# A change to a kernel

A Trainium2 kernel in raw Bass. Each change is traced through the code before it is run; then its result is given, and at the end why.

## The inputs

From the reference program:

~~~python
D_MODEL = 1024
BATCH = 1
SEQ = 256
DEPTH = 2
CHUNK = 64
NORM_EPS = 1e-6
ROPE_BASE = 10000.0
RET_HEADS = 4
RET_DK = 128
RET_DV = 128
RET_QK_W = RET_HEADS * RET_DK
RET_W = RET_HEADS * RET_DV
RET_GN_EPS = 1e-5
RWKV_HEAD = 64
RWKV_HEADS = 8
RWKV_W = RWKV_HEADS * RWKV_HEAD
RWKV_DECAY_LORA = 64
RWKV_AAA_LORA = 64
RWKV_GATE_LORA = 160
RWKV_GN_EPS = 64e-5
RWKV_SPLITS = (RWKV_W, 2 * RWKV_W, 3 * RWKV_W, 3 * RWKV_W + RWKV_DECAY_LORA, 3 * RWKV_W + RWKV_DECAY_LORA + RWKV_AAA_LORA)
RWKV_COLS = 3 * RWKV_W + RWKV_DECAY_LORA + RWKV_AAA_LORA + RWKV_GATE_LORA
MLA_HEADS = 8
MLA_Q_LORA = 256
MLA_KV_LORA = 128
MLA_NOPE = 64
MLA_ROPE = 32
MLA_V = 64
MLA_W = MLA_HEADS * MLA_V
Q_BLOCK = 128
N_BRANCH = 3
BRANCH_W = 512
IN_SIZES = (RET_QK_W, RET_QK_W, RET_W, RET_W, RWKV_COLS, MLA_Q_LORA, MLA_KV_LORA + MLA_ROPE, N_BRANCH * D_MODEL)
IN_SPLITS = tuple(np.cumsum(IN_SIZES)[:-1].tolist())
IN_COLS = sum(IN_SIZES)
D_FF = 2816
N_EXPERTS = 8
TOP_K = 2
~~~

The reference program's inputs, by name, type and shape:

~~~text
x: float32 [1, 256, 1024]
positions: int32 [1, 256]
attn_norm: float32 [2, 1024]
w_in: float32 [2, 1024, 7360]
rwkv_mu: float32 [2, 1824]
rwkv_w0: float32 [2, 512]
rwkv_w2: float32 [2, 64, 512]
rwkv_a0: float32 [2, 512]
rwkv_a2: float32 [2, 64, 512]
rwkv_g2: float32 [2, 160, 512]
rwkv_k_k: float32 [2, 512]
rwkv_k_a: float32 [2, 512]
rwkv_r_k: float32 [2, 8, 64]
rwkv_lnx_w: float32 [2, 512]
mla_q_norm: float32 [2, 256]
mla_w_qb: float32 [2, 256, 768]
mla_kv_norm: float32 [2, 128]
mla_w_kvb: float32 [2, 128, 1024]
w_branch: float32 [2, 3, 512, 1024]
w_o: float32 [2, 1024, 1024]
ffn_norm: float32 [2, 1024]
ffn_w_gate: float32 [1, 1024, 2816]
ffn_w_up: float32 [1, 1024, 2816]
ffn_w_down: float32 [1, 2816, 1024]
moe_router: float32 [1, 1024, 8]
moe_w_gate: float32 [1, 8, 1024, 3584]
moe_w_up: float32 [1, 8, 1024, 3584]
moe_w_down: float32 [1, 8, 3584, 1024]
final_norm: float32 [1024]
~~~

## The kernel

This version passes the check below. Parts that the changes do not touch are left out, as marked.

~~~python
import numpy as np
import concourse.bass as bass
from concourse import mybir
F32 = mybir.dt.float32
I32 = mybir.dt.int32
ALU = mybir.AluOpType
ACT = mybir.ActivationFunctionType
AX = mybir.AxisListType
P = 128
SEQ, D, DEPTH, CHUNK = 256, 1024, 2, 64
T = SEQ // P
KD = D // P
# ... lines 13 to 22 left out
BANKS = 8
# ... lines 24 to 30 left out
CAP = (64, 96)
GROUPS = (2, 3)
GROUP = 32
SEL = CAP[0] + CAP[1]
C_RET, C_RWKV, C_MLA, C_GATE = 0, 2048, 2048 + RWCOLS, 2048 + RWCOLS + MLAC
def constants():
# ... lines 37 to 65 left out
    c["slots"] = np.tile(np.arange(1, max(CAP) + 1, dtype=np.float64), (P, 1))
    c["order"] = np.tile(np.array([1e6] + list(range(1, NE))), (P, 1))
    c["rank"] = np.tile(np.array([j // 2 if j % 2 else (NE // 2 - 1 + j // 2 if j else NE - 1) for j in range(NE)]), (P, 1))
    c["base"] = np.tile(np.array([SEL * (j // 2) + CAP[0] * (j % 2) - 1 for j in range(NE)]), (P, 1))
    c["caps"] = np.tile(np.array([CAP[j % 2] for j in range(NE)]), (P, 1))
# ... lines 71 to 74 left out
    c["earlier"] = np.tile((np.arange(NE)[None, :] < np.arange(NE)[:, None]).reshape(1, -1), (P, 1))
# ... lines 76 to 85 left out
for _n, _v in enumerate(VECTORS[1:]):
# ... lines 87 to 108 left out
IN_PANELS = [(C_RWKV + 1536, LORA), (C_RWKV, 512), (C_RWKV + 512, 512), (C_RWKV + 1024, 512),
# ... lines 110 to 112 left out
def layer_jobs(l):
    A, V = "act", "vec"
    out = [(f"nT{t}{u}", V) for t in range(T) for u in range(2)]
    out += [(f"in{j}_{t}", A) for j in range(8) for t in range(T)]
# ... lines 117 to 164 left out
JOB_AT = {n: i for i, (n, _) in enumerate(JOBS)}
def place_jobs():
    bank_of, before, last = {}, {}, {b: -1 for b in range(BANKS)}
    for k, (name, _) in enumerate(JOBS):
# ... lines 169 to 173 left out
        b = min(allowed, key=lambda i: last[i])
        bank_of[name], before[name] = b, last[b]
        last[b] = k
    return bank_of, before
BANK_OF, BEFORE = place_jobs()
PANELS = panels()
PAIRS = NE // 2
FURTHER = 6
ITEMS = NE + FURTHER
HALVES = 42
UNITS = 21
SLOTS = 9
ROUNDS = 4
STRAIGHT = 2
# ... lines 188 to 194 stand in the diff
    return sum(e == eng for _, e in JOBS[:k + 1])
def slot_tables():
    opening, steady = [n % SLOTS for n in range(2 * UNITS)], []
    often = seldom = 0
    for n in range(2 * UNITS):
        if n * 2 % 7 < 2:
            steady.append(6 + seldom % 3)
            seldom += 1
        else:
            steady.append(often % 6)
            often += 1
    name = {i: opening[2 * UNITS - SLOTS + n] for n, i in enumerate(dict.fromkeys(steady))}
# ... lines 207 to 224 left out
class Own:
    def __init__(self, eng, name, step_sem, freed_sem):
        self.eng, self.name, self.step_sem, self.freed_sem = eng, name, step_sem, freed_sem
        self.count, self.last = {}, None
    def step(self, ins, sem=None):
# ... lines 230 to 232 left out
        self.last = (sem, self.count[id(sem)])
# ... lines 234 to 237 left out
    def settle(self):
        self.eng.wait_ge(*self.last)
class Signals:
    def __init__(self, nc):
# ... lines 242 to 280 left out
        self.vec_step = new("vec_step")
# ... lines 282 to 322 left out
        self.ey_stored = new("ey_stored")
# ... lines 324 to 337 left out
        self.ey_ready = new("ey_ready")
# ... lines 339 to 341 left out
        self.act_last_ready = new("act_last_ready")
        self.vec_last_ready = new("vec_last_ready")
# ... lines 344 to 348 left out
def build(nc, x, positions, all_gains, w_in, rwkv_mu, rwkv_w0, rwkv_w2, rwkv_a0, rwkv_a2, rwkv_g2, rwkv_k_k,
# ... lines 350 to 402 left out
    B = at[0]
# ... lines 404 to 412 left out
    mkT = [sb(f"mkT{g}", [P, 4, SEQ], where=w) for g, w in enumerate((B + 8192, B + 24576))]
# ... lines 414 to 436 left out
    sigs = [sb(f"sig{n}", [P, 2, T, 512], where=w) for n, w in enumerate((E, E + 8192, ec_at))]
# ... lines 438 to 444 left out
    k_hi = [sb(f"k_hi{n}", [P, QUARTER], F32R, where=w) for n, w in enumerate(
# ... lines 446 to 449 left out
    g_hi = [sb(f"g_hi{n}", [P, QUARTER], F32R, where=w) for n, w in enumerate(
# ... lines 451 to 462 left out
    slots = [sb(f"slot{i}", [P, 2 * HALF], where=w) for i, w in enumerate(slot_at)]
# ... lines 464 to 466 left out
    ey = sb("ey", [P, 768], where=B + 47360)
    selT = sb("selT", [P, 2, SEQ], where=B + 50432)
    assert 40960 + (KD + T) * SEL * 4 == 47360
    ehT_at = ec_at + 16384
    ehT = sb("ehT", [P, 28, max(CAP)], where=ehT_at)
# ... lines 472 to 494 left out
    wide_router = sb("wide_router", [P, KD, GROUP], where=hn_at)
# ... lines 496 to 500 left out
    ey_rows = nc.dram_tensor("ey_rows", [EY_ROWS, D], F32, kind="Internal").ap()
# ... lines 502 to 517 left out
    psum = nc.alloc_psum_tensor("bank", [P, BANKS * 512], F32)
    banks = [psum[:, 512 * i:512 * i + 512] for i in range(BANKS)]
    TURN = 6 * 512
# ... lines 521 to 527 left out
    def product(eng, job):
        eng.wait_ge(s.product_ready, JOB_AT[job] + 1)
        return banks[BANK_OF[job]]
    def read_out(eng, job):
        k = JOB_AT[job]
        eng.wait_ge(freed[JOBS[k][1]], freed_count(k, JOBS[k][1]))
    def used_up(n):
        kind, l, j, _ = PANELS[n]
# ... lines 536 to 541 left out
    FIRST_FFN = next(m for m, p in enumerate(PANELS) if p[0] == "ffn_gate")
# ... lines 543 to 549 left out
    def in_half_used(eng, l, q):
        if q % 2:
            eng.wait_ge(s.product_ready, JOB_AT[f"in{q // 2}_1.{l}"] + 1)
        else:
            eng.wait_ge(s.i_half_used, NIN // 2 * l + q // 2 + 1)
    def ffn_half_used(eng, q):
        if q < 24 and q % 2:
            eng.wait_ge(s.product_ready, JOB_AT[f"f{'gu'[q // 2 % 2]}{q // 4}1.0"] + 1)
        else:
            eng.wait_ge(s.f_half_used, q // 2 + 1 if q < 24 else q - 24 + 13)
    def g_quarter(l, n, ring=ring):
        return ring[:, PANELS.index(("gate", l, n // 4, 1)) % RING, QUARTER * (n % 4):QUARTER * (n % 4) + QUARTER]
    def g_quarter_used(eng, l, n):
        if n % 4 == 3:
            eng.wait_ge(s.product_ready, JOB_AT[f"gt{n // 4 * 2 + 1}.{l}"] + 1)
        else:
            eng.wait_ge(s.g_used, QUARTERS // 4 * 3 * l + n // 4 * 3 + n % 4 + 1)
    def g_panel_loaded(eng, l, n):
        if n % 4 == 0:
            m = PANELS.index(("gate", l, n // 4, 1))
            eng.wait_ge(slot_loaded[m % RING], panel_loaded(m))
# ... lines 571 to 575 left out
    def kind_of(j, last):
        return 1 - j if last else j
    def done_halves(eng, pair, j, n):
        eng.wait_ge(s.half_done, pair * (2 * HALVES) + (HALVES * j + n))
    def glu_bank(j, r):
        return 1536 * ((j + r) % 2)
    def by_group(a, r):
        return a.rearrange("p (g n) -> p g n", n=256 if r < 3 else P)
    def glu_cols(j, k, r):
        n = 256 if r < 3 else P
        at_, width = glu_bank(j, r), GROUPS[k] * n
        both = psum[:, at_:at_ + 2 * width].rearrange("p (g u n) -> p g u n", u=2, n=n)
# ... lines 588 to 595 stand in the diff
        return w.rearrange("(p c) n -> p c n", p=P)
    def factor(m, t):
        return stat[:, 0, T * m + t:T * m + t + 1]
    blk = nc.Block()
    block = blk.__enter__()
    @block.sync
    def _(sp):
        sp.dma_start(cst[:, 0:P], const[:, 0:P]).then_inc(s.ident_loaded, 16)
        sp.dma_start(h[:, 0, :], x[0, 0:P, :]).then_inc(x_loaded[0], 16)
        def unit(e, j, u, opening, part=slice(0, 2 * HALF), sem=None):
            i = slot_of(opening, UNITS * j + u)
            src = moe_units[e, u:u + 1].rearrange("o q (p n) -> p (o q n)", p=P)
            sp.dma_start(slots[i][:, part], src[:, part]).then_inc(sem or unit_loaded[i], 16)
        def first_free(u):
            if u == 0:
                sp.wait_ge(s.product_ready, JOB_AT["br111.1"] + 1)
            elif u == 4:
                sp.wait_ge(s.merged_done, 2 * 2 * T)
            elif u == 5:
                read_out(sp, "gT11.1")
            elif u in (6, 7):
                sp.wait_ge(*used_up(NPAN - 8 + u))
            elif u == 8:
                sp.wait_ge(s.product_ready, JOB_AT["router.1"] + 1)
        for n, (kind, l, j, _) in enumerate(PANELS):
            if n == NPAN - 1:
                sp.wait_ge(s.rwkv_done, 2 * T)
                unit(slice(0, 1), 0, 0, True, slice(0, HALF), s.first_half_loaded)
            if n == RING:
                sp.dma_start(cst[:, P:], const[:, P:]).then_inc(s.const_loaded, 16)
            if n >= RING:
                sp.wait_ge(*used_up(n - RING))
            if n == PANELS.index(("gate", 0, 3, 1)):
                sp.dma_start(ey_rows[ALWAYS_STORED:EY_ROWS, :], zeros[:, :]).then_inc(s.ey_stored, 16)
            slot = ring[:, n % RING, :]
            sem = slot_loaded[n % RING]
            def cols(w, c0, width):
                k = w.shape[0] // P
                dst = slot[:, 0:k * width].rearrange("p (c n) -> p c n", c=k)
                sp.dma_start(dst, rows(w)[:, :, c0:c0 + width]).then_inc(sem, 16)
            if n < 2:
                c0, width = IN_PANELS[j]
                for part, loaded in ((slice(0, 4), s.early_loaded[n]), (slice(4, KD), sem)):
                    sp.dma_start(slot[:, part.start * width:part.stop * width].rearrange("p (c n) -> p c n", c=4),
                                 rows(w_in[l])[:, part, c0:c0 + width]).then_inc(loaded, 16)
                    if n == 0 and part.start == 0:
                        sp.dma_start(h[:, 1, :], x[0, P:2 * P, :]).then_inc(x_loaded[1], 16)
# ... lines 643 to 646 left out
            elif kind == "lora":
                sp.dma_start(slot[0:64, 0:512], rwkv_w2[l]).then_inc(sem, 16)
                sp.dma_start(slot[64:128, 0:512], rwkv_a2[l]).then_inc(sem, 16)
                sp.dma_start(slot[:, 512:1024], rwkv_g2[l, 0:128, :]).then_inc(sem, 16)
                sp.dma_start(slot[0:32, 1024:1536], rwkv_g2[l, 128:160, :]).then_inc(sem, 16)
            elif kind == "mla":
                sp.dma_start(slot[:, 0:1536].rearrange("p (c n) -> p c n", c=2), rows(mla_w_qb[l])).then_inc(sem, 16)
                sp.dma_start(slot[:, 1536:2560], mla_w_kvb[l]).then_inc(sem, 16)
            elif kind == "branch":
                cols(w_branch[l, j], 0, D)
            elif kind == "o" and j:
                for part, loaded in ((slice(0, 4), s.o_half_loaded), (slice(4, KD), sem)):
                    sp.dma_start(slot[:, part.start * 512:part.stop * 512].rearrange("p (c n) -> p c n", c=4),
                                 rows(w_o[l])[:, part, 512:1024]).then_inc(loaded, 16)
# ... lines 661 to 668 left out
        for u in range(UNITS):
            if u == SLOTS:
                sp.wait_ge(s.ey_stored, 16)
            if u < SLOTS:
                first_free(u)
            else:
                sp.wait_ge(s.half_done, freed_by(True, u))
            unit(slice(0, 1), 0, u, True, slice(0 if u else HALF, 2 * HALF))
        sp.wait_ge(s.pairs_ready, 1)
        sp.wait_ge(s.items_ready, 1)
        sp_last = sp.value_load(pairs_of[0:1, 0:1], min_val=PAIRS - 1, max_val=ITEMS // 2 - 1)
        def item_units(e, pair, j, opening, stored, last=False):
            for u in range(UNITS):
                sp.wait_ge(s.half_done, pair * (2 * HALVES) + freed_by(opening, UNITS * j + u))
                if last and u == UNITS - 1:
                    unit(bass.ds(e, 1), j, u, opening, slice(0, HALF))
                    unit(bass.ds(e, 1), j, u, opening, slice(HALF, 2 * HALF), s.last_half_loaded)
                else:
# ... lines 687 to 700 stand in the diff
        item_units(item_id(1), 0, 1, True, (0, 0))
        with sp.Fori(0, middle) as n:
            item_units(item_id(n * 2 + 2), n + 1, 0, False, (n * SEL + CAP[0], 1))
            item_units(item_id(n * 2 + 3), n + 1, 1, False, (n * SEL + SEL, 0))
        item_units(item_id(middle * 2 + 3), middle + 1, 0, False, (middle * SEL + CAP[0], 1))
        item_units(item_id(sp_last * 2), sp_last, 1, False, (sp_last * SEL + CAP[0], 1), True)
        for t in range(T):
            for u in range(2):
                cols = slice(512 * u, 512 * u + 512)
                sp.wait_ge(s.fin_ready, 2 * t + u + 1)
                sp.dma_start(out[0, t * P:(t + 1) * P, cols], fin[:, t, cols]).then_inc(s.out_stored, 16)
        sp.wait_ge(s.out_stored, 16 * 2 * T)
    @block.gpsimd
    def _(pool):
# ... lines 715 to 781 left out
        pool.wait_ge(s.product_ready, JOB_AT["yT11.1"] + 1)
        pool.wait_ge(s.router_loaded, 16)
        G.tensor_tensor(wide_router[:].rearrange("p c n -> p (c n)"), cst[:, 0:KD * GROUP], cst[:, 0:KD * GROUP], ALU.subtract)\
            .then_inc(s.router_wide, 1)
        for p in range(4):
            part = slice(GROUP * p, GROUP * p + GROUP)
            pool.wait_ge(s.router_wide, p + 1)
            G.tensor_copy(fold[part, :], cst[part, GROUP * p:GROUP * p + NE]).then_inc(s.router_wide, 1)
        pool.wait_ge(s.router_wide, 5)
        G.tensor_copy(wide_router[:, :, 0:NE], router[:]).then_inc(s.router_wide, 1)
        pool.wait_ge(s.pairs_ready, 1)
        last_pair = pool.value_load(pairs_of[0:1, 0:1], min_val=PAIRS - 1, max_val=ITEMS // 2 - 1)
# ... lines 794 to 800 stand in the diff
        pool.wait_ge(s.index_ready, 1)
        G.tensor_copy(place_of[:], placed).then_inc(s.index_ready, 1)
        pool.wait_ge(s.index_ready, 2)
        for j in range(2):
            for t in range(T):
                pool.indirect_dma_start(back[j][:, t, :], None, ey_rows[:, :], bass.IndirectOffsetOnAxis(
                    ap=place_of[:, T * j + t:T * j + t + 1], axis=0)).then_inc(s.back_loaded, 16)
    @block.scalar
    def _(act):
        own = Own(act, "act", s.act_step, s.freed_act)
        A = nc.scalar
# ... lines 812 to 817 left out
        def copy_out(job, dst, cols=None, rows_=P, scale=1.0):
            b = product(act, job)
            src = b[0:rows_, 0:cols or 512]
            if len(dst.shape) == 3:
                src = src.rearrange("p (a b) -> p a b", a=dst.shape[1])
            own.free(A.activation(dst, src, ACT.Copy, scale=scale), job)
        act.dma_start(gain_cols[:], all_gains).then_inc(s.gain_loaded, 16)
        act.wait_ge(s.ident_loaded, 16)
        own.step(A.activation(den[:, 0, 0:1], C("ident", 0, 1), ACT.Copy))
        for l in range(DEPTH):
            if l:
                act.wait_ge(s.gain_loaded, 16)
            def in_hi(q):
                src, width = in_half(l, q)
# ... lines 832 to 840 left out
                own.step(A.activation(i_hi[:, (q + 1) % 4, 0:width], src, ACT.Copy), s.i_hi_ready)
# ... lines 842 to 844 left out
            for t in range(T):
# ... lines 846 to 848 left out
                for u in range(2):
                    four, tok = slice(4 * u, 4 * u + 4), slice(t * P, (t + 1) * P)
                    read_out(act, f"nT{t}{u}.{l}")
                    own.step(A.activation(ix_hi[:, four, tok], hnT[:, four, tok], ACT.Copy), s.i_x_hi_ready)
# ... lines 853 to 858 left out
            for j, (c0, width) in enumerate(IN_PANELS):
# ... lines 860 to 864 left out
                for t in range(T):
                    if j < 4:
                        o = 1536 if j == 0 else 512 * (j - 1)
                        dst = pr[:, t, o:o + width]
                    elif j < 8:
                        dst = raw[:, j - 4, t, :]
                    else:
                        dst = qa[:, t, :]
                    copy_out(f"in{j}_{t}.{l}", dst, width, scale=factor(2 * l, t))
# ... lines 874 to 894 left out
                if j == 7:
                    own.settle()
                    own.step(A.activation(raw[:, 3, :, :], raw[:, 3, :, :], ACT.Silu), s.silu_g_ready)
                    for t in range(T):
                        b = product(act, f"loT{t}.{l}")
                        own.step(A.activation(loT[:, t, 0:256], b[:, 0:256], ACT.Copy))
                        own.free(A.activation(loT[0:32, t, 256:384], b[0:32, 256:384], ACT.Copy), f"loT{t}.{l}")
# ... lines 902 to 911 left out
            own.step(A.activation(gx_hi[:], hnT[:], ACT.Copy), s.gx_hi_ready)
# ... lines 913 to 918 left out
            for t in range(T):
                b = product(act, f"cT{t}.{l}")
                for i in range(3):
                    ins = A.activation(cT[:, i, t * P:(t + 1) * P], b[:, i * P:(i + 1) * P], ACT.Copy,
# ... lines 923 to 928 left out
            def g_high(n):
# ... lines 930 to 934 left out
                own.step(A.activation(g_hi[G_PLACE[n]][:], g_quarter(l, n), ACT.Copy), s.act_g_hi_ready)
# ... lines 936 to 941 left out
            for t in range(T):
                for u in range(2):
                    b = product(act, f"mk{t}{u}.{l}")
                    kv = b[:].rearrange("p (h e) -> p h e", h=4)
                    own.step(A.activation(mk[:, t, 4 * u:4 * u + 4, 0:64], kv[:, :, 0:64], ACT.Copy))
                    own.free(A.activation(mv[:, t, 4 * u:4 * u + 4, :], kv[:, :, 64:128], ACT.Copy),
# ... lines 948 to 967 left out
            for u in range(4):
                copy_out(f"mT0{u}.{l}", mqT[0:QK, 2 * u:2 * u + 2, :], rows_=QK)
            for u in range(4):
                copy_out(f"mT1{u}.{l}", mkT[u // 2][0:QK, 2 * (u % 2):2 * (u % 2) + 2, :], rows_=QK)
# ... lines 972 to 985 left out
            def gn_root(m, c0):
                act.wait_ge(s.gn_var_ready, 3 * l + m + 1)
                own.step(A.activation(stat[:, 4, c0:c0 + 8], stat[:, 4, c0:c0 + 8], ACT.Sqrt), s.gn_root_ready)
            def turned_tile(t):
                b, tok = product(act, f"yT1{t}.{l}"), slice(t * P, (t + 1) * P)
                turned = b[:].rearrange("p (c n) -> p c n", c=4)
                if t:
                    own.step(A.activation(yT1_hi[:, :, tok], turned, ACT.Copy), s.last_y_hi_ready)
                else:
                    own.step(A.activation(yT1_hi[:, :, tok], turned, ACT.Copy))
                    own.free(A.activation(tmp[:, 1, :], b[:], ACT.Copy), f"yT1{t}.{l}")
# ... lines 997 to 999 left out
            def merged_high(t):
                own.settle()
                for u in range(2):
                    part = slice(4 * u, 4 * u + 4), slice(t * P, (t + 1) * P)
                    own.step(A.activation(gT_hi[:, part[0], part[1]], gT[:, part[0], part[1]], ACT.Copy),
                             s.k_x_hi_ready)
            def k_high(n):
                src, m = k_quarter(l, n)
# ... lines 1008 to 1011 left out
                own.step(A.activation(k_hi_of(l, n)[:], src, ACT.Copy), s.k_hi_ready)
# ... lines 1013 to 1061 left out
            def ffn_high(q):
                src, width = ffn_half(q)
# ... lines 1064 to 1068 left out
                own.step(A.activation(f_hi[:, q % 4, 0:width], src, ACT.Copy), s.f_hi_ready)
# ... lines 1070 to 1072 left out
            for t in range(T):
                read_out(act, f"o1{t}.{l}")
                norm_squares(2 * l + 1, t)
                if l:
                    norm_root(2 * l + 1, t)
                    if t:
                        b = product(act, "rp0.1")
                        own.free(A.activation(lT[:, 0, :], b[:, 0:P], ACT.Copy), "rp0.1")
                for u in range(2 if l == 0 else 0):
                    four, tok = slice(4 * u, 4 * u + 4), slice(t * P, (t + 1) * P)
                    read_out(act, f"fT{t}{u}.0")
                    own.step(A.activation(fx_hi[:, four, tok], fxT[:, four, tok], ACT.Copy), s.f_x_hi_ready)
            if l == 0:
                for q in range(2, 36):
# ... lines 1087 to 1103 left out
                    if q % 4 == 1 and 9 <= q <= 29:
                        j = (q - 9) // 4
                        k = FFN_COLS[j] // P
                        for t in range(T):
                            b = product(act, f"hT{j}{t}.0")
                            own.step(A.activation(hmT_hi[:, 4 * j:4 * j + k, t * P:(t + 1) * P],
                                                  b[:, 0:k * P].rearrange("p (c n) -> p c n", c=k), ACT.Copy),
# ... lines 1111 to 1113 left out
        def gathered_out(k):
            act.wait_ge(s.gathered, 2 * k + 1)
            o = CAP[0] * k
            for c in range(4):
                A.activation(xg[:, c, o:o + CAP[k]], psum[:, TURN + P * c:TURN + P * c + CAP[k]], ACT.Copy,
                             scale=gains[:, 1, 1, c:c + 1]).then_inc(s.act_xg_ready, 1)
        def pair_out(pair):
            act.wait_ge(s.gathered, pair * 3 + 5)
            for c in range(3):
                A.activation(xg[:, c, :], psum[:, SEL * c:SEL * c + SEL], ACT.Copy,
                             scale=gains[:, 1, 1, c:c + 1]).then_inc(s.act_xg_ready, 1)
        A.activation(den[:, 0, 0:1], C("ident", 0, 1), ACT.Silu).then_inc(s.ey_ready, 1)
        gathered_out(0)
        def turn_of_two(pair, first, last):
            for j in range(2):
                k = kind_of(j, last)
                for r in range(ROUNDS):
                    gate_, _, width = glu_cols(j, k, r)
                    done_halves(act, pair, j, round_end(r))
                    glus(act, pair, 4 * j + r)
                    A.activation(by_group(esg[:, 0:width], r), gate_, ACT.Silu).then_inc(s.silu_ready, 1)
                if j and last:
                    act.wait_ge(s.sel_turned, 1)
                    A.activation(selT[:].rearrange("p g n -> p (g n)"), psum[:, 0:2 * SEQ], ACT.Copy)\
                        .then_inc(s.selT_ready, 1)
                elif j:
                    pair_out(pair)
# ... lines 1141 to 1154 stand in the diff
        with act.Fori(1, last_pair) as pair:
            turn_of_two(pair, False, False)
        turn_of_two(last_pair, False, True)
        A.activation(den[:, 0, 0:1], C("ident", 0, 1), ACT.Sqrt)
        for t in range(T):
            for u in range(2):
                act.wait_ge(s.h_added, 2 * t + u + 1)
                part = t, slice(512 * u, 512 * u + 512)
                own.step(A.activation(hn[:, part[0], part[1]], h[:, part[0], part[1]], ACT.Square, scale=D ** -0.5,
                                      accum_out=stat[:, 7, t:t + 1] if u else factor(4, t)), s.half_sum_ready)
        for t in range(T):
            norm_root(4, t)
    @block.tensor
    def _(pe):
        M, TR = nc.tensor.matmul, nc.tensor.transpose
        ident = C("ident")
        used = [0]
        def bank(job):
# ... lines 1173 to 1176 left out
            return banks[BANK_OF[job]]
# ... lines 1178 to 1190 left out
        def transpose_rows(job, src, t, u, blocks=False):
            b = bank(job)
            for i in range(4):
                n = 4 * u + i
                cols = slice(n * P, n * P + P) if blocks else slice(n, D, KD)
                ins = TR(b[:, i * P:(i + 1) * P], src[:, t, cols], ident)
            done(ins)
        def transpose_tile(job, src, t, u, step):
            b = bank(job)
            for i in range(4):
                ins = TR(b[:, i * P:(i + 1) * P], src[:, t, 4 * u + i::step], ident)
            done(ins)
        def project(job, lhs, slot, k, width, t, c0=0, row=None):
            b = bank(job)
            w = slot[:, 0:k * (row or width)].rearrange("p (c n) -> p c n", c=k)
            for c in range(k):
                ins = M(b[:, 0:width], lhs[:, c, t * P:(t + 1) * P], w[:, c, c0:c0 + width], start=c == 0,
                        stop=c == k - 1)
            done(ins)
        def three(dst, x, hi, lo, c, t, cols, start, stop):
            tok = slice(t * P, (t + 1) * P)
            for n, (a, v) in enumerate(((x[0], hi), (x[0], lo), (x[1], hi))):
                ins = M(dst, a[:, c, tok], v[:, cols], start=start and n == 0, stop=stop and n == 2,
                        skip_group_check=True)
            return ins
        def keep_on(dst, n):
            for _ in range(n):
                M(dst[:, 0:128], ident, ident, start=True, stop=True)
        pe.wait_ge(s.ident_loaded, 16)
        keep_on(bank("nT00.0"), 5)
        for l in range(DEPTH):
            for t in range(T):
# ... lines 1223 to 1228 left out
                if l == 0:
                    keep_on(banks[BANK_OF["in0_0.0"]], (4, 2)[t])
            for j, (_, width) in enumerate(IN_PANELS):
# ... lines 1232 to 1239 left out
                bs = [bank(f"in{j}_{t}.{l}") for t in range(T)]
                order = [(r, t) for t in range(T) for r in range(2)] if j == 0 else \
                    [(r, t) for r in range(2) for t in range(T)]
                for r, t in order:
                    q = 2 * j + r
                    lo, _ = in_half(l, q, ring_lo)
# ... lines 1246 to 1313 left out
            def gate_units(a, b_):
                for m in range(a, b_):
# ... lines 1316 to 1324 left out
                    dst = banks[BANK_OF[f"gt{n // 4 * 2 + t}.{l}"]]
                    ins = three(dst[:], (gx_hi, gx_lo), g_hi[G_PLACE[n]], g_quarter(l, n, ring_lo), x, t,
# ... lines 1327 to 1334 left out
            for q, src in enumerate((mq, mk)):
                if q:
                    pe.wait_ge(s.mla_key_ready, T * (l + 1))
                for u in range(4):
                    b = bank(f"mT{q}{u}.{l}")
                    for i in range(2):
                        for t in range(T):
                            ins = TR(b[0:QK, 256 * i + 128 * t:256 * i + 128 * t + 128], src[:, t, 2 * u + i, :],
# ... lines 1343 to 1347 left out
            def turn_mixer_inputs(t):
                for hp in range(4):
                    b = bank(f"kT{t}{hp}.{l}")
                    for i, (src, c0) in enumerate(scan_in):
                        ins = TR(b[:, i * P:(i + 1) * P], src[:, t, c0 + hp * P:c0 + (hp + 1) * P], ident)
# ... lines 1353 to 1401 left out
            def branch_part(n, u, t, slot, a, b_):
                if a == 0:
                    bank(f"br{n}{u}{t}.{l}")
                dst = banks[BANK_OF[f"br{n}{u}{t}.{l}"]]
                for c in range(a, b_):
                    ins = M(dst[:], yT[n][:, c, t * P:(t + 1) * P], slot[:, D * c + 512 * u:D * c + 512 * u + 512],
                            start=c == 0, stop=c == 3, skip_group_check=True)
# ... lines 1409 to 1412 left out
            for t in range(T):
# ... lines 1414 to 1418 left out
                for hp in range(4):
                    read_out(pe, f"kT{t}{hp}.{l}")
                    bs = [bank(f"M{t}{4 * e + hp}.{l}") for e in range(2)]
                    for a in range(2):
                        for c, ch in enumerate(chunks):
                            for e, b in enumerate(bs):
                                half = slice(64 * e, 64 * e + 64)
                                ins = M(b[ch, 128 * a:128 * a + 128], tT[half, hp, 256 + 128 * a + 64 * c:320 + 128 * a + 64 * c],
                                        tT[half, hp, 0:256].rearrange("p (a n) -> p a n", a=2)[:, :, ch],
# ... lines 1428 to 1490 left out
                for c, ch in enumerate(chunks):
# ... lines 1492 to 1497 left out
                def correction(n):
# ... lines 1499 to 1501 left out
                    for e in range(2):
                        b = bank(f"dU{n}{e}.{l}")
                        half = slice(64 * e, 64 * e + 64)
                        for hp in range(4):
                            ins = M(b[o, 64 * hp:64 * hp + 64], nw[half, hp, o], st[half, n - 1, hp, :],
                                    start=True, stop=True)
                        done(ins)
                def state_sum(n):
                    o = chunks[n % 2]
                    b = bank(f"S{n + 1}.{l}")
                    for hp in range(4):
                        for e in range(2):
                            hh = slice((2 * hp + e) * 64, (2 * hp + e) * 64 + 64)
                            dst = b[64 * e:64 * e + 64, 64 * hp:64 * hp + 64]
                            M(dst, ab[o, t, hh], uu[o, t, hh], start=True, stop=False)
                            ins = M(dst, pr[o, t, 512 + hh.start:512 + hh.stop],
# ... lines 1518 to 1553 left out
                for e, b in enumerate(bs):
                    for hp in range(4):
                        hh = slice((2 * hp + e) * 64, (2 * hp + e) * 64 + 64)
                        for ch in chunks:
                            dst = b[ch, 64 * hp:64 * hp + 64]
                            M(dst, m1[ch, 4 * e + hp, 192:256], vcol[ch, hh], start=hp == 0, stop=False,
                              skip_group_check=True)
                            ins = M(dst, m1[ch, 4 * e + hp, 64:128], uu[ch, t, hh], start=False, stop=hp == 3,
                                    skip_group_check=True)
                ins.then_inc(s.y_pairs_done, 1)
                def from_state(c, e):
                    half, n = slice(64 * e, 64 * e + 64), 2 * t + c
                    for hp in range(4 if n else 0):
                        ins = M(bs[e][chunks[c], 64 * hp:64 * hp + 64], tT[half, hp, 128 + 64 * c:192 + 64 * c],
                                st[half, n - 1, hp, :], start=False, stop=True, skip_group_check=True)
# ... lines 1569 to 1572 left out
                last = [from_state(1 - e, e) for e in range(2)]
                (last[1] or last[0]).then_inc(s.product_ready, 2)
# ... lines 1575 to 1629 left out
            if l == 0:
# ... lines 1631 to 1640 left out
                for j in range(6):
                    w_ = FFN_COLS[j]
                    for g, jobs in enumerate(("fg", "fu")):
# ... lines 1644 to 1648 left out
                        for r, t in order:
# ... lines 1650 to 1658 left out
                            lo, _ = ffn_half(q, ring_lo)
# ... lines 1660 to 1670 left out
                for j in range(6):
# ... lines 1672 to 1679 left out
                    for r, t in order:
                        q = 24 + 2 * j + r
                        ffn_split(q)
                        lo, _ = ffn_half(q, ring_lo)
# ... lines 1684 to 1696 left out
        def router_part(t):
            b = bank(f"rp{t}.1")
            for u in range(2):
                read_out(pe, f"fT{t}{u}.1")
                for p in range(4):
                    ins = M(b[GROUP * p:GROUP * p + GROUP, 0:P], wide_router[:, 4 * u + p, :], hnT[:, 4 * u + p, t * P:(t + 1) * P],
                            start=u == 0, stop=u == 1, skip_group_check=True)
# ... lines 1704 to 1706 left out
        b_idle = banks[7]
# ... lines 1708 to 1728 left out
        keep_on(next(banks[i] for i in range(5) if i != BANK_OF["rank.1"]), 2)
        def gather(k):
            width = 128 if k == 0 else CAP[1]
            for c in range(KD):
                to = TURN + P * c
                for t in range(T):
                    ins = M(psum[:, to:to + width], h[:, t, c * P:c * P + P],
                            sel[:, t, CAP[0] * k:CAP[0] * k + width], start=t == 0, stop=t == T - 1)
                if c % 4 == 3:
                    ins.then_inc(s.gathered, 1)
        def gather_pair():
            for c in range(KD):
                to = 512 * (c // 3) + SEL * (c % 3)
                for t in range(T):
                    ins = M(psum[:, to:to + SEL], h[:, t, c * P:c * P + P], sel[:, t, :], start=t == 0, stop=t == T - 1)
# ... lines 1744 to 1757 left out
        def turn(pair, j, k, r):
# ... lines 1759 to 1761 left out
            for g in range(GROUPS[k]):
                part = psum[:, TURN + width * g:TURN + width * g + width].rearrange("p (q n k) -> p n q k", q=4, k=GROUP)
                for n in range(width // P):
                    at_ = width * g + P * n
                    ins = TR(part[:, n], ehm[:, r % 2, at_:at_ + P], ident)
            ins.then_inc(s.turned, 1)
        def turn_of_two(pair, first, last):
            for j in range(2):
                k = kind_of(j, last)
                def half(q):
                    u = UNITS * j + q // 2
                    loads, again = loads_before(first, u)
                    if first and j == q == 0:
                        pe.wait_ge(s.first_half_loaded, 16)
                    elif last and j and q == HALVES - 1:
                        pe.wait_ge(s.last_half_loaded, 16)
                    elif q % 2 == 0 or first and j == 0 and q == 1:
                        pe.wait_ge(unit_loaded[slot_of(first, u)], pair * (16 * again) + 16 * (loads + 1))
                    return slots[slot_of(first, u)][:, HALF * (q % 2):HALF * (q % 2) + HALF]
                for r in range(ROUNDS):
# ... lines 1782 to 1785 left out
                    elif r == 1:
                        pe.wait_ge(s.ey_ready, pair * 2 + (j + 1))
                    elif r > 1:
                        glus(pe, pair, 4 * j + r - 1)
                    for m in range(KD // chunks_):
                        w = half(8 * r + m).rearrange("p (c q n) -> p c q n", c=chunks_, q=4)
                        if r == m == 0:
                            gathered_tokens(None if first else pair, j)
                        for c in range(chunks_):
                            x = chunks_ * m + c
                            for i in range(GROUPS[k]):
                                o = CAP[0] * k + GROUP * i
                                to = base + width * i
                                for p in range(4):
                                    ins = M(psum[GROUP * p:GROUP * p + GROUP, to:to + width], xg[:, x, o:o + GROUP],
                                            w[:, c, p, :], start=x == 0 and to % 512 == 0, stop=x == KD - 1,
                                            skip_group_check=True)
                        ins.then_inc(s.half_done, 1)
                        if r in (1, 2) and m == 3 or r == 3 and m == 1:
                            turn(pair, j, k, r - 1)
                glus(pe, pair, 4 * j + 3)
                for m in range(14):
# ... lines 1808 to 1823 stand in the diff
                        pe.wait_ge(s.sel_ready, 2)
                        gather(1)
                    if m == 5 and j and not last:
                        pe.wait_ge(s.sel_ready, pair + 3)
                        gather_pair()
                    if m == 5 and j and last:
                        pe.wait_ge(s.last_sel_ready, 1)
                        for g in range(2):
                            for t in range(T):
                                ins = TR(psum[:, SEQ * g + P * t:SEQ * g + P * t + P], sel4[:, t, P * g:P * g + P], ident)
                        ins.then_inc(s.sel_turned, 1)
        for pair in range(STRAIGHT):
            turn_of_two(pair, pair == 0, False)
        pe.wait_ge(s.pairs_ready, 1)
        last_pair = pe.value_load(pairs_of[0:1, 0:1], min_val=PAIRS - 1, max_val=ITEMS // 2 - 1)
        with nc.Fori(STRAIGHT, last_pair, engines=bass.OrderedEngineSet([pe.engine]), hint_back_edge=True) as pair:
            turn_of_two(pair, False, False)
# ... lines 1841 to 1853 stand in the diff
        own = Own(dve, "vec", s.vec_step, s.freed_vec)
        V = nc.vector
        step, settle, free = own.step, own.settle, own.free
        def tt(out_, a, b, op):
            return V.tensor_tensor(out_, a, b, op)
        def norm_variance(m, t):
            dve.wait_ge(s.sumsq_ready, T * m + t + 1)
            step(V.tensor_scalar(factor(m, t), factor(m, t), 1.0 / D, EPS, ALU.mult, ALU.add), s.var_ready)
        def norm_factor(m, t):
            dve.wait_ge(s.root_ready, T * m + t + 1)
            step(V.reciprocal(factor(m, t), factor(m, t)), s.factor_ready)
        def transposed(name, l, g, t, u, dst):
            b = product(dve, f"{name}{t}{u}.{l}")
            free(tt(dst[:, 4 * u:4 * u + 4, t * P:(t + 1) * P], b[:].rearrange("p (c n) -> p c n", c=4),
# ... lines 1868 to 1872 left out
        def group_variance(y, squares, c0, width, eps):
            mean, var = stat[:, 3, c0:c0 + 8], stat[:, 4, c0:c0 + 8]
# ... lines 1875 to 1887 left out
        def group_scale(y, c0, width, m):
            var = stat[:, 4, c0:c0 + 8]
# ... lines 1890 to 1895 left out
        for l in range(DEPTH):
            if l == 0:
                dve.wait_ge(s.gain_loaded, 16)
            def in_lo(q):
                src, width = in_half(l, q)
                dve.wait_ge(s.i_hi_ready, NIN * l + q + 1)
                lo, _ = in_half(l, q, ring_lo)
                step(tt(lo, src, i_hi[:, (q + 1) % 4, 0:width].bitcast(F32), ALU.subtract), s.i_lo_ready)
# ... lines 1904 to 1935 left out
            if l == 0:
# ... lines 1937 to 1947 left out
                for part in TWO_PI:
                    step(V.scalar_tensor_tensor(out=sinT[:], in0=cosT[:], scalar=-part, in1=sinT[:], op0=ALU.mult,
# ... lines 1950 to 1959 left out
            for j, (a, b_) in enumerate(((1536, RWCOLS), (0, 512), (512, 1024), (1024, 1536))):
# ... lines 1961 to 2036 left out
            for t in range(T):
                b = banks[BANK_OF[f"cum{t}.{l}"]]
# ... lines 2039 to 2105 left out
            def merged_low(t):
                dve.wait_ge(s.k_x_hi_ready, 4 * l + 2 * t + 2)
                for u in range(2):
                    part = slice(4 * u, 4 * u + 4), slice(t * P, (t + 1) * P)
                    step(tt(gT_lo[:, part[0], part[1]], gT[:, part[0], part[1]],
                            gT_hi[:, part[0], part[1]].bitcast(F32), ALU.subtract), s.m_lo_ready)
# ... lines 2112 to 2133 left out
            for t in range(T):
# ... lines 2135 to 2141 left out
                for c0 in range(0, P, 2 * DIAG):
                    q = slice(c0, c0 + 2 * DIAG)
                    step(V.tensor_copy(pairs32[q, :, :], m1[q, :, c0 % CHUNK:c0 % CHUNK + 2 * DIAG]))
# ... lines 2145 to 2237 left out
            parts = [gated(1, u, 0) for u in range(2)]
            turned_low(1)
            settle()
            for u in range(2):
                step(tt(merged[:, 0, 512 * u:512 * u + 512], sigs[0][:, u, 0, :], parts[u], ALU.add), s.merged_done)
# ... lines 2243 to 2249 left out
            def ffn_low(q):
                src, width = ffn_half(q)
                dve.wait_ge(s.f_hi_ready, q + 1)
                lo, _ = ffn_half(q, ring_lo)
                step(tt(lo, src, f_hi[:, q % 4, 0:width].bitcast(F32), ALU.subtract), s.f_lo_ready)
# ... lines 2255 to 2313 left out
        R = lambda i: rt[:, i, :, :]
# ... lines 2315 to 2330 left out
        for t in range(T):
            step(V.tensor_scalar(sel[:, t, CAP[0]:P], C("slots", 0, P - CAP[0]), 0.0, None, ALU.mult))
# ... lines 2333 to 2349 left out
        def select(k, row):
            for t in range(T):
                ins = ts(sel[:, t, CAP[0] * k:CAP[0] * k + CAP[k]], C("slots", 0, CAP[k]), row(t), factor(3, t),
# ... lines 2353 to 2358 left out
        def gathered_out(k):
            dve.wait_ge(s.gathered, 2 * k + 2)
            o = CAP[0] * k
            tt(xg[:, 4:KD, o:o + CAP[k]], banks[7].rearrange("p (c n) -> p c n", c=4)[:, :, 0:CAP[k]],
               wide(gains[:, 1, 1, 4:KD], CAP[k]), ALU.mult).then_inc(s.vec_xg_ready, 1)
        def pair_out(pair):
            for u, (c0, n) in enumerate(((3, 3), (6, 2))):
                dve.wait_ge(s.gathered, pair * 3 + (6 + u))
                tt(xg[:, c0:c0 + n, :], banks[1 + u][:, 0:n * SEL].rearrange("p (c n) -> p c n", c=n),
                   wide(gains[:, 1, 1, c0:c0 + n], SEL), ALU.mult).then_inc(s.vec_xg_ready, 1)
# ... lines 2369 to 2464 left out
        def places():
# ... lines 2466 to 2477 left out
            step(stt(out=R(14), in0=R(12), scalar=float(CAP[0]), in1=R(14), op0=ALU.mult, op1=ALU.add))
# ... lines 2479 to 2482 left out
            step(stt(out=R(14), in0=R(13), scalar=float(SEL - 2 * CAP[0]), in1=R(14), op0=ALU.mult, op1=ALU.add))
# ... lines 2484 to 2521 left out
        def last_item(pair):
            for t in range(T):
                at_ = bass.ds(pair * 2 + ITEMS * t, 1)
                V.tensor_copy(weight[:, t:t + 1], column(comb, at_))
                ins = ts(sel4[:, t, :].rearrange("p (g q k) -> p g q k", g=2, q=4),
                         C("slots", 0, CAP[0]).rearrange("p (g k) -> p g k", g=2).unsqueeze(2)
                         .to_broadcast([P, 2, 4, GROUP]), column(spos, at_), None, ALU.is_equal)
            ins.then_inc(s.last_sel_ready, 1)
        def turn_of_two(pair, first, last):
            for j in range(2):
                k = kind_of(j, last)
                for r in range(ROUNDS):
                    _, up, width = glu_cols(j, k, r)
                    dve.wait_ge(s.silu_ready, pair * 8 + (4 * j + r + 1))
                    tt(by_group(ehm[:, r % 2, 0:width], r), up, by_group(esg[:, 0:width], r), ALU.mult).then_inc(s.glu_ready, 1)
                    if r == 1 and j and last:
                        last_item(pair)
                    elif r == 1 and j:
                        for n in range(2):
                            ins = select(n, lambda t: column(spos, bass.ds(pair * 2 + (n + 2 + ITEMS * t), 1)))
# ... lines 2542 to 2546 left out
                    tokens = GROUP * GROUPS[k]
                    V.tensor_copy(ehT[:, 8 * r:8 * r + n, 0:tokens].rearrange("p c (g k) -> p g c k", k=GROUP),
                                  psum[:, TURN:TURN + n * tokens].rearrange("p (g c k) -> p g c k", c=n, k=GROUP))\
# ... lines 2550 to 2558 left out
                            places_of_two()
                if j and last:
                    for n in range(2 * T):
                        add_back(n)
                elif j:
                    pair_out(pair)
                elif first:
                    gathered_out(1)
        turn_of_two(0, True, False)
        settle()
        last_pair = dve.value_load(pairs_of[0:1, 0:1], min_val=PAIRS - 1, max_val=ITEMS // 2 - 1)
        with dve.Fori(1, last_pair) as pair:
# ... lines 2571 to 2579 stand in the diff
                hs = h[:, t, 512 * u:512 * u + 512].rearrange("p (q n) -> p q n", q=2)
                of_item = psum[:, 2048 * t + 1024 * u:2048 * t + 1024 * u + 1024].rearrange("p (q n) -> p q n", q=2)[:, :, 0:256]
                stt(out=hs, in0=of_item, scalar=weight[:, t:t + 1], in1=hs, op0=ALU.mult, op1=ALU.add)\
                    .then_inc(s.h_added, 1)
        dve.wait_ge(s.fgain_loaded, 16)
        for t in range(T):
            dve.wait_ge(s.half_sum_ready, T + t + 1)
            step(V.tensor_scalar(factor(4, t), factor(4, t), stat[:, 7, t:t + 1], EPS, ALU.add, ALU.add), s.var_ready)
        for t in range(T):
            norm_factor(4, t)
            settle()
# ... lines 2591 to 2606 left out
def expert_units(gate, up, down):
    def of(r, width):
        both = np.stack([w[:, :, 1024 * r:1024 * r + width].reshape(NE, D, 4, width // 4) for w in (gate, up)], 3)
        chunks_ = HALF // width
        both = both.reshape(NE, D // P // chunks_, chunks_, P, 2 * width)
        return both.transpose(0, 1, 3, 2, 4).reshape(NE, D // P // chunks_, 2 * P * HALF)
    parts = [of(r, 1024 if r < 3 else 512) for r in range(ROUNDS)]
    parts.append(down.reshape(NE, 7, 4, P, D).transpose(0, 1, 3, 2, 4).reshape(NE, 7, 2 * P * HALF))
    return np.ascontiguousarray(np.concatenate(parts, 1))
# ... lines 2616 to 2637 left out
~~~

## The check

Each version is built for the chip and then run in the instruction-level simulator with its race detector on. The run must end, and the outputs must be finite and agree with the reference within bounds. A version can fail by a data race, a semaphore race, a deadlock, NaN or inf, wrong values, a read of memory that it has not written, or a refusal by the build. The simulator fills memory that was never written with NaN and refuses most reads of bytes that still belong to an earlier tile.

## Change 1, to the kernel above

~~~diff
--- before.py
+++ after.py
@@ -188,7 +188,6 @@
 ZERO_ROW = SEL * ITEMS // 2
 EY_ROWS = ZERO_ROW + 32
 ALWAYS_STORED = SEL * (PAIRS - 1)
-STORED = 16 * 4 * (GROUP // 8)
 def round_end(r):
     return 8 * r + 8 if r < 3 else 28
 def freed_count(k, eng):
@@ -588,8 +587,11 @@
         return both[:, :, 0, :], both[:, :, 1, :], width
     def glus(eng, pair, n):
         eng.wait_ge(s.glu_ready, pair * 8 + (n + 1))
-    def ey_free(eng, pair, j):
-        eng.wait_ge(s.ey_stored, pair * (2 * STORED) + (STORED * j + 16))
+    def down_parts(j, k):
+        parts = [(GROUP * (2 * g + c), g, 1536 * j, 512 * c, 512) for g in range(2) for c in range(2)]
+        return [parts] + [[(GROUP * p, 2, 1536 * j + 512, 256 * p, 256) for p in range(4)]] * (GROUPS[k] > 2)
+    def ey_free(eng, pair, j, last):
+        eng.wait_ge(s.ey_stored, pair * 192 + ((128 if last else 64) * j + 16))
     def panel_loaded(n):
         return 16 * sum(PANELS[m][3] for m in range(n + 1) if m % RING == n % RING)
     def rows(w):
@@ -687,14 +689,11 @@
                     unit(bass.ds(e, 1), j, u, opening)
                 if u == 7:
                     row, k = stored
-                    rows_, groups = CAP[k], GROUPS[k]
                     sp.wait_ge(s.ey_ready, pair * 2 + (j + 1))
-                    for p in range(4):
-                        dst = ey_rows[bass.ds(row, rows_), 256 * p:256 * p + 256].rearrange("(g k) n -> k g n", k=GROUP)
-                        for eighth in range(0, GROUP, 8):
-                            src = ey[GROUP * p + eighth:GROUP * p + eighth + 8, 0:256 * groups]
-                            sp.dma_start(dst[eighth:eighth + 8], src.rearrange("k (g n) -> k g n", n=256))\
-                                .then_inc(s.ey_stored, 16)
+                    for b, parts in enumerate(down_parts(0, k)):
+                        for to, i, _, c0, n in parts:
+                            sp.dma_start(ey_rows[bass.ds(row + GROUP * i, GROUP), c0:c0 + n],
+                                         ey[to:to + GROUP, 512 * b:512 * b + n]).then_inc(s.ey_stored, 16)
         def item_id(i):
             return sp.value_load(items[0:1, bass.ds(i, 1)], min_val=0, max_val=NE - 1)
         middle = sp.value_load(pairs_of[0:1, 1:2], min_val=PAIRS - 2, max_val=ITEMS // 2 - 2)
@@ -794,7 +793,7 @@
         pool.wait_ge(s.gathered, last_pair * 3 + 4)
         pool.wait_ge(s.half_done, last_pair * (2 * HALVES) + (2 * LAST_USE[BACK_SLOT] + 2))
         pool.wait_ge(s.place_ready, 1)
-        pool.wait_ge(s.ey_stored, last_pair * (2 * STORED) + (STORED + 16))
+        pool.wait_ge(s.ey_stored, last_pair * 192 + (128 + 16))
         chosen = place_f[:, 0, :]
         placed = place_f[:, 1, :]
         G.tensor_tensor(placed, chosen, C("ones", 0, 2 * T), ALU.mult).then_inc(s.index_ready, 1)
@@ -1141,14 +1140,12 @@
                 elif first:
                     gathered_out(1)
                 done_halves(act, pair, j, HALVES)
-                ey_free(act, pair, j)
+                ey_free(act, pair, j, last)
                 if j and last:
                     A.activation(ey[:, 0:256], banks[3][:, 0:256], ACT.Copy).then_inc(s.act_last_ready, 1)
                 else:
-                    groups, apart = GROUPS[k], 256 * (j + 1)
-                    acc = psum[:, 1536 * j:1536 * j + groups * apart].rearrange("p (g n) -> p g n", g=groups)
-                    A.activation(ey[:, 0:256 * groups].rearrange("p (g n) -> p g n", n=256), acc[:, :, 0:256], ACT.Copy)\
-                        .then_inc(s.ey_ready, 1)
+                    n = 256 * GROUPS[k]
+                    A.activation(ey[:, 0:n], psum[:, 1536 * j:1536 * j + n], ACT.Copy).then_inc(s.ey_ready, 1)
         turn_of_two(0, True, False)
         act.wait_ge(s.pairs_ready, 1)
         last_pair = act.value_load(pairs_of[0:1, 0:1], min_val=PAIRS - 1, max_val=ITEMS // 2 - 1)
@@ -1808,16 +1805,15 @@
                     q = 28 + m
                     if m == 3:
                         turn(pair, j, k, 3)
-                    w = half(q).rearrange("p (c q n) -> p c q n", c=2, q=4)
+                    w = half(q).rearrange("p (c n) -> p c n", c=2)
                     for c in range(2):
                         x = 2 * m + c
                         if x % 8 == 0:
                             pe.wait_ge(s.eht_ready, pair * 8 + (4 * j + x // 8 + 2))
-                        for i in range(GROUPS[k]):
-                            o = 1536 * j + 256 * (j + 1) * i
-                            for p in range(4):
-                                ins = M(psum[GROUP * p:GROUP * p + GROUP, o:o + 256], ehT[:, x, GROUP * i:GROUP * i + GROUP],
-                                        w[:, c, p, :], start=x == 0 and o % 512 == 0, stop=x == 27, skip_group_check=True)
+                        for parts in down_parts(j, k):
+                            for to, i, o, c0, n in parts:
+                                ins = M(psum[to:to + GROUP, o:o + n], ehT[:, x, GROUP * i:GROUP * i + GROUP],
+                                        w[:, c, c0:c0 + n], start=x == 0, stop=x == 27, skip_group_check=True)
                     ins.then_inc(s.half_done, 1)
                     if m == 5 and j == 0 and first:
                         pe.wait_ge(s.eht_ready, 5)
@@ -1841,13 +1837,16 @@
         turn_of_two(last_pair, False, True)
         pe.wait_ge(s.selT_ready, 1)
         for t in range(T):
-            for g in range(2):
-                if t == 0:
-                    pe.wait_ge((s.act_last_ready, s.vec_last_ready)[g], 1)
-                for p in range(4):
-                    part = slice(GROUP * p, GROUP * p + GROUP)
-                    ins = M(psum[:, 2048 * t + 512 * p:2048 * t + 512 * p + 256], selT[part, g, P * t:P * t + P],
-                            ey[part, 256 * g:256 * g + 256], start=g == 0, stop=g == 1, skip_group_check=True)
+            if t == 0:
+                pe.wait_ge(s.act_last_ready, 1)
+                pe.wait_ge(s.vec_last_ready, 1)
+            for turn_ in range(2):
+                for g in range(2):
+                    for c in range(2):
+                        p, u = 2 * g + c, (g + turn_) % 2
+                        part, o = slice(GROUP * p, GROUP * p + GROUP), 2048 * t + 512 * (2 * c + u)
+                        ins = M(psum[:, o:o + 256], selT[part, g, P * t:P * t + P], ey[part, 256 * u:256 * u + 256],
+                                start=turn_ == 0, stop=turn_ == 1, skip_group_check=True)
             ins.then_inc(s.scattered, 1)
     @block.vector
     def _(dve):
@@ -2571,9 +2570,9 @@
             turn_of_two(pair, False, False)
         turn_of_two(last_pair, False, True)
         done_halves(dve, last_pair, 1, HALVES)
-        ey_free(dve, last_pair, 1)
-        settle()
-        V.tensor_copy(ey[:, 256:512], banks[4][:, 0:256]).then_inc(s.vec_last_ready, 1)
+        ey_free(dve, last_pair, 1, True)
+        settle()
+        V.tensor_copy(ey[:, 256:512], banks[3][:, 256:512]).then_inc(s.vec_last_ready, 1)
         for t in range(T):
             dve.wait_ge(s.scattered, t + 1)
             for u in range(2):
~~~

### Trace

1. Hunks in order.
 - `STORED` goes.
 - `down_parts(j, k)` is new, and `ey_free` counts 192 per pair, with 64 or 128 for j=1.
 - SP's stores of `ey` to `ey_rows` become 4 or 8 DMAs on `ey_stored`.
 - Pool's wait on `ey_stored` changes.
 - ACT's copy of the down product becomes one contiguous read of `256 * GROUPS[k]` columns.
 - PE's down matmuls use 512 columns and new quadrants (banks 0, 1 for j=0; banks 3, 4 for j=1).
 - The final scatter gets a new order and both waits up front.
 - DVE's last copy moves from bank 4 to `banks[3][:, 256:512]`.

2. `down_parts` by hand. For k=0 the parts are (0, 0, 1536j, 0, 512), (32, 0, 1536j, 512, 512), (64, 1, 1536j, 0, 512), (96, 1, 1536j, 512, 512). For k=1 four more follow: partition 32p, group 2, column 1536j+512, weight columns 256p, width 256. `[[...]] * (GROUPS[k] > 2)` repeats once or not at all. Each (bank, quadrant) pair belongs to exactly one accumulation group.

3. Does `start=x == 0` on every part clear another group's bits? The Trainium skill's PSUM page puts the cleared zone at the whole bank on the quadrants written. Each output here is 32 partitions on one quadrant, and no other group lives in that bank and quadrant. No group loses its sum. Widths of 512 and 256 fp32 start at 0, 512, 1536 and 2048, so none crosses a bank.

4. Weight view. The down unit is 7 units of 4 chunks by 1024 columns per partition, so a half is 2048 columns, and `"p (c n) -> p c n", c=2` gives n=1024. `w[:, c, c0:c0 + n]` ends at 1024 at most. The inner tuple does not rebind `c`. The mathematics is the old product placed elsewhere.

5. Do the down writes hit banks still being read? `glus(pe, pair, 4 * j + 3)` waits for GLU rounds 0 to 2 of the item, which frees the banks that the down product writes. `turn(pair, j, k, 3)` and `gather(1)` start from `TURN`, column 3072, so they use banks 6 and 7. `gather_pair` writes banks 0-2 during j=1, while down uses 3 and 4. `sel_turned` writes bank 0 during the last j=1. The next item's round 0 uses bank 3 after j=0 and bank 0 after j=1, and round 1 first waits `s.ey_ready, pair * 2 + (j + 1)`. The new footprint lies inside the old ranges.

6. ACT copy. With k=0, n=512 reads one bank. With k=1, n=768 reads the full first bank and 256 columns of the next, all four quadrants written. `ey` holds 768 columns, so the result fits.

7. SP stores. For item 0: row 0, k=0, wait `ey_ready` 2 (one from the early Silu, one from item 0). Block 0 sends `ey[0:32, 0:512]` to rows 0-31, columns 0-511; `ey[32:64]` to the same rows, columns 512-1023; `ey[64:96]` and `ey[96:128]` to rows 32-63. For k=1, block 1 sends `ey[32p.., 512:768]` to rows row+64 onward, columns 256p. That matches step 2. The largest row end is 6*160+64+96 = 1120, equal to `ZERO_ROW`, so nothing spills.

8. Counts on `ey_stored`. The zeros store gives 16. Item 0 adds 4*16 = 64 and item 1 adds 128, which is 192 per pair. `ey_free` at pair 0, j=1 waits 80; at pair 1, j=0 waits 208; at pair 1, j=1 waits 272. For the last pair, j=0 is kind 1, so j=1 waits last*192+144. Pool waits the same figure. Each equals everything issued so far, because the next store needs an `ey_ready` that ACT gives after that wait. Partial completions therefore cannot satisfy it early, and no wait asks for more than is issued.

9. Scatter values. The last item is kind 0 in slot j=1, so `ey` quadrant 2g+c holds group g, columns 512c to 512c+511. `sel4` repeats each group's slots over the four quadrants, so `selT[part, g, ...]` matches. Output block 2c+u, stored at 2048t+512(2c+u), is model column 256(2c+u), as DVE's `of_item` expects. In turn 0, g=0 starts u=0 and g=1 starts u=1; turn 1 adds the other group. Values agree.

10. Scatter row tiles. For t=0 the order of (row tile, bank) is (0,0), (1,2), (2,1), (3,3), (0,1), (1,3), (2,0), (3,2). Each bank gets writes from two row tiles, where before a bank kept one. Could the fifth overlap the third in bank 1? The PSUM page says different row tiles may not access a bank at the same time and leaves synchronisation to software; no wait stands between them. Tiles start a few nanoseconds apart, so row tile 0 may begin again while row tile 2 still streams. This is a possible collision, depending on whether the simulator models row tile overlap.

11. Scatter against the evacuation. t=0 writes banks 0-3. `act_last_ready` and `vec_last_ready` are both awaited first, which covers the two reads of bank 3, and `selT_ready` covers bank 0. Closed.

12. The last evacuation itself. ACT: `done_halves(act, pair, j, HALVES)`, `ey_free(act, pair, j, last)`, then reads `banks[3][:, 0:256]`. DVE: `done_halves(dve, last_pair, 1, HALVES)`, `ey_free(dve, last_pair, 1, True)`, `settle()`, then reads `banks[3][:, 256:512]`. Does anything order the two? `act_last_ready` is awaited only by PE, and `settle()` waits on DVE's own earlier step. Both engines are released by the same two thresholds.

13. Does that matter for reads at disjoint columns? The PSUM page says yes: ScalarE and VectorE on one bank and quadrant collide, reads with reads included. Both span all 128 partitions for 256 columns, so they overlap once both start. Before, DVE read bank 4, which is what the 512-column spacing for j=1 gave. The printed neighbours keep the two engines apart: `gathered_out` uses banks 6 and 7, `pair_out` uses bank 0 against 1 and 2, and a GLU round's DVE read waits on `silu_ready`. The SBUF writes to `ey` are disjoint, so the conflict is of bank only.

14. Weighing. Arithmetic, counts, shapes and the `ey` reuse all close. Two unordered PSUM sharings remain: ACT and DVE reading bank 3 after the last down product, met first and released by the same events on every schedule, then possibly the scatter's row tiles. The forecast is a PSUM bank conflict reported as a race. The doubt is whether the checker counts two reads.

Verdict before the run: it fails with a data race (chance of passing: 30 in 100).

### Result

The version failed with a data race.

~~~text
PsumBankConflict: PSUM bank conflict (core 0): DVE READ(bank) and the earlier Activation READ(bank) both use PSUM bank 3, partitions 0-31, and nothing orders them: the earlier instruction is Activation instruction #576 and engine DVE is only synchronized with Activation instructions through #574.
Prior Instruction I-2982 : ACT Activation wait:S[ey_stored]>=R[Activation_tmp_2979] out=[dt.float32@ey_159_set:[[768, 128], [1, 256]]] in=[dt.float32@bank_set+1536:[[4096, 128], [1, 256]], 0, 1, 0] func=ActivationFunctionType.Copy  update:S[act_last_ready]++1
Current Instruction I-14906 : DVE TensorCopy wait:S[vec_step]>=466 out=[dt.float32@ey_159_set+256:[[768, 128], [1, 256]]] in=[dt.float32@bank_set+1792:[[4096, 128], [1, 256]]]  update:S[vec_last_ready]++1
~~~

## Trying a fix

Steps 12 and 13 found it: ACT #576 reads `bank_set+1536`, DVE I-14906 reads `bank_set+1792`, both in bank 3, and DVE knows Activation only through #574. DVE must wait for `act_last_ready`. Step 10's row tiles sharing banks in the scatter are the same slip and need a wait too.

~~~diff
--- before.py
+++ after.py
@@ -1848,5 +1848,7 @@
                         ins = M(psum[:, o:o + 256], selT[part, g, P * t:P * t + P], ey[part, 256 * u:256 * u + 256],
                                 start=turn_ == 0, stop=turn_ == 1, skip_group_check=True)
-            ins.then_inc(s.scattered, 1)
+                ins.then_inc(s.scattered, 1)
+                if turn_ == 0:
+                    pe.wait_ge(s.scattered, 2 * t + 1)
     @block.vector
     def _(dve):
@@ -2572,8 +2574,9 @@
         done_halves(dve, last_pair, 1, HALVES)
         ey_free(dve, last_pair, 1, True)
+        dve.wait_ge(s.act_last_ready, 1)
         settle()
         V.tensor_copy(ey[:, 256:512], banks[3][:, 256:512]).then_inc(s.vec_last_ready, 1)
         for t in range(T):
-            dve.wait_ge(s.scattered, t + 1)
+            dve.wait_ge(s.scattered, 2 * t + 2)
             for u in range(2):
                 hs = h[:, t, 512 * u:512 * u + 512].rearrange("p (q n) -> p q n", q=2)
~~~

ACT's increment follows its read of bank 3, so the DVE read is ordered, and ACT waits for nothing DVE does afterwards. In the scatter, turn 1 starts only after turn 0 has completed. `scattered` now reaches 2 and 4, which the DVE waits for. The risk is a left-out use of `scattered`, or a fault in the new stores or down product that the first one hid; both look unlikely. Chance of passing: 85 in 100.

The patched version passed the check.

The pass confirms that DVE's wait on `act_last_ready` cures the reported conflict; the patched version was not run on a chip. It gives up the overlap of the two copies out of bank 3. The wait between the scatter's turns answers step 10, but no run tested it alone. The forecast's "ACT waits for nothing DVE does afterwards" is false: ACT later waits for `h_added`, though only after its increment.

## Why change 1 failed

The Trainium skill's PSUM page decides it: two engines that access one bank and quadrant at the same time collide, reads with reads and disjoint columns included. After the change ACT and DVE both read bank 3, and nothing orders the two reads. Before the change DVE read `banks[4][:, 0:256]`, so the two engines used different banks and needed no wait.

On a chip the page gives `PSUM_COLLISION`, status 1004, and mostly wrong data when such reads overlap; this kernel on a chip is not run.

The trace in hindsight. The forecast was right. Steps 12 and 13 decided it, and they hold. The message settles step 14's doubt whether two reads count. The numbers recounted hold: 64 and 128 per item, 192 per pair, waits 80, 208, 272 and last*192+144, row end 1120.

Step 10's doubt, the row-tile overlap, was not reached by the first run: DVE stopped before its copy, and the scatter needs `vec_last_ready`. The order it lists is the code's. The patched version waits between the two turns, so the runs do not show whether the checker would have reported that overlap. Step 5's account of rounds partly rests on left-out lines.

To carry over. When a change packs a matmul result into fewer PSUM banks, list every engine that touches each bank: two engines that access one bank and quadrant, even only to read it and at disjoint columns, must be ordered, by a wait between them or by a chain of waits.
